# A change to a kernel

A Trainium2 kernel in Tile. Each change is traced through the code before it is run; then its result is given, and at the end why.

## The inputs

From the reference program:

~~~python
D_MODEL = 1024
BATCH = 1
SEQ = 2048
DEPTH = 1
BRANCH_WIDTH = D_MODEL // 2
NORM_EPS = 1e-6
RET_HEADS = 4
RET_DK = BRANCH_WIDTH // (2 * RET_HEADS)
RET_DV = BRANCH_WIDTH // RET_HEADS
RET_CHUNK = 128
ROPE_BASE = 10000.0
MAX_POS_OFFSET = 1024
GLA_HEADS = 4
GLA_DK = BRANCH_WIDTH // (2 * GLA_HEADS)
GLA_DV = BRANCH_WIDTH // GLA_HEADS
GLA_GATE_RANK = 16
GLA_GATE_NORMALIZER = 16.0
GLA_CHUNK = 64
SSD_HEAD_DIM = 64
SSD_HEADS = BRANCH_WIDTH // SSD_HEAD_DIM
SSD_GROUPS = 2
SSD_STATE = 128
SSD_CONV = 4
SSD_CHUNK = 128
SSD_CONV_CH = BRANCH_WIDTH + 2 * SSD_GROUPS * SSD_STATE
RWKV_HEAD_DIM = 64
RWKV_HEADS = BRANCH_WIDTH // RWKV_HEAD_DIM
RWKV_DECAY_RANK = 64
RWKV_ICL_RANK = 64
RWKV_SHIFT_WIDTH = 3 * BRANCH_WIDTH + RWKV_DECAY_RANK + RWKV_ICL_RANK
RWKV_LN_EPS = 64e-5
MEM_TOKENS = 256
MEM_HEADS = 4
MEM_HEAD_DIM = 64
MEM_WIDTH = MEM_HEADS * MEM_HEAD_DIM
N_BRANCHES = 5
IN_TOTAL = sum(IN_SIZES)
kernel_name = 'hybrid_ret_gla_ssd_rwkv7_mem'
~~~

The reference program's inputs, by name, type and shape:

~~~text
x: float32 [1, 2048, 1024]
mem: float32 [1, 256, 1024]
positions: int32 [1, 2048]
norm_g: float32 [1, 1024]
w_in: float32 [1, 1024, 12184]
gla_gk_w2: float32 [1, 16, 256]
gla_gk_b: float32 [1, 256]
gla_norm_g: float32 [1, 128]
ssd_conv_w: float32 [1, 4, 1024]
ssd_conv_b: float32 [1, 1024]
ssd_dt_bias: float32 [1, 8]
ssd_a_log: float32 [1, 8]
ssd_d: float32 [1, 8]
ssd_norm_g: float32 [1, 512]
rwkv_mu: float32 [1, 1664]
rwkv_w0: float32 [1, 512]
rwkv_w2: float32 [1, 64, 512]
rwkv_a0: float32 [1, 512]
rwkv_a2: float32 [1, 64, 512]
rwkv_k_k: float32 [1, 512]
rwkv_k_a: float32 [1, 512]
rwkv_r_k: float32 [1, 8, 64]
rwkv_ln_g: float32 [1, 512]
rwkv_ln_b: float32 [1, 512]
mem_norm_g: float32 [1, 1024]
w_mem_kv: float32 [1, 1024, 512]
w_up_ret: float32 [1, 512, 1024]
w_up_gla: float32 [1, 512, 1024]
w_up_ssd: float32 [1, 512, 1024]
w_up_rwkv: float32 [1, 512, 1024]
w_up_mem: float32 [1, 256, 1024]
w_out: float32 [1, 1024, 1024]
final_norm_g: float32 [1024]
~~~

## The kernel

This version passes the check below. Parts that the changes do not touch are left out, as marked.

~~~python
from contextlib import ExitStack
import numpy as np
import concourse.bass as bass
import concourse.tile as tile
from concourse import mybir
from concourse._compat import with_exitstack
F32 = mybir.dt.float32
F32R = mybir.dt.float32r
I32 = mybir.dt.int32
AF = mybir.ActivationFunctionType
ALU = mybir.AluOpType
AX = mybir.AxisListType
PSUM = bass.MemoryType.PSUM
P = 128
T = 512
SEQ = 2048
D = 1024
KT = D // P
EPS = 1e-6
RW_EPS = 64e-5
BETA = 0.5 * float(np.exp(-0.5))
LN2 = float(np.log(2.0))
_OFF = {}
_o = 0
for _n, _s in (("ret_q", 256), ("ret_k", 256), ("ret_v", 512), ("ret_g", 512),
               ("gla_q", 256), ("gla_k", 256), ("gla_v", 512), ("gla_gk", 16), ("gla_g", 512),
               ("ssd_xbc", 1024), ("ssd_dt", 8), ("ssd_z", 512),
               ("rwkv", 1664), ("rwkv_g", 512), ("mem_q", 256), ("gates", 5120)):
    _OFF[_n] = _o
    _o += _s
def _groups():
    g = {}
    cols = []
    def add(name, c):
        g[name] = len(cols)
        cols.append(np.asarray(c, np.int64))
    def nat(name, key, n):
        for i in range(n):
            add(f"{name}{i}", _OFF[key] + 128 * i + np.arange(128))
    half = np.concatenate([64 * h + 2 * np.arange(32) for h in range(4)])
    for nm in ("q", "k"):
        add(f"ret_{nm}A", _OFF[f"ret_{nm}"] + half)
        add(f"ret_{nm}B", _OFF[f"ret_{nm}"] + half + 1)
    nat("ret_g", "ret_g", 4)
    nat("gla_q", "gla_q", 2)
# ... lines 46 to 50 left out
    nat("rw_g", "rwkv_g", 4)
    nat("mem_q", "mem_q", 2)
    misc = np.full(128, -1, np.int64)
    misc[0:16] = _OFF["gla_gk"] + np.arange(16)
# ... lines 55 to 58 left out
GRP, GCOLS = _groups()
NG = len(GCOLS)
BR = {"ret": 0, "gla": 1, "ssd": 2, "rwkv": 3, "mem": 4}
BRK = {"ret": 4, "gla": 4, "ssd": 4, "rwkv": 4, "mem": 2}
_PCOL = {}
# ... lines 64 to 69 left out
NPAR = _pc
_CCOL = {}
# ... lines 72 to 77 left out
NCST = _cc
INV_FREQ = (
# ... lines 80 to 84 left out
def _constants():
    c = np.zeros((128, NCST), np.float32)
    def put(name, a):
        o, s = _CCOL[name]
        c[:, o:o + s] = a
# ... lines 90 to 94 left out
    put("tri", i[:, None] <= i[None, :])
    am = np.zeros((128, 128))
    s = i % 64
    am[:, :64] = s[:, None] < np.arange(64)[None, :]
    am[:, 64:] = s[:, None] <= np.arange(64)[None, :]
    put("am", am)
    lg = np.log(1.0 - 2.0 ** (-5.0 - np.arange(4)))
    diff = i[None, :] - i[:, None]
    dec = np.stack([np.where(diff >= 0, np.exp(np.minimum(lg[h] * diff, 0.0)), 0.0) * 0.125
                    for h in range(4)], 1)
    put("dec", dec.reshape(128, 512))
    hh = i // 64
    qd = np.stack([np.exp(lg[2 * p + hh][:, None] * (i[None, :] + 1.0)) for p in range(2)], 1)
    put("qd", qd.reshape(128, 256))
    put("kd", np.exp(lg[None, :] * (127.0 - i[:, None])) * 0.125)
    put("gC", np.stack([np.exp(lg[2 * p + hh] * 128.0) for p in range(2)], 1))
    inv = np.asarray([float.fromhex(v) for v in INV_FREQ.split()], np.float32)
    put("inv", np.tile(inv, 4)[:, None])
    rst = np.ones((128, 128))
    rst[:, ::64] = 0.0
    put("rst", rst)
    bd = ((i[:, None] // 64 == i[None, :] // 64) & (i[:, None] <= i[None, :])).astype(np.int32)
    return c, bd
class K:
    def __init__(self, ctx, tc, a, nsc, dbg):
        self.ctx, self.tc, self.nc, self.a, self.nsc, self.dbg = ctx, tc, tc.nc, a, nsc, dbg
        nc = self.nc
        self.cp = ctx.enter_context(tc.tile_pool(name="cp", bufs=1))
        self.xp = ctx.enter_context(tc.tile_pool(name="xp", bufs=1))
        self.wp = ctx.enter_context(tc.tile_pool(name="wp", bufs=2))
        self.sp = ctx.enter_context(tc.tile_pool(name="sp", bufs=1))
        self.dp = ctx.enter_context(tc.tile_pool(name="dp", bufs=2, space=bass.MemoryType.DRAM))
        self.pp = ctx.enter_context(tc.tile_pool(name="pp", bufs=1, space=PSUM))
        self.n = 0
        self.strict = True
        self.fq, self.bg = [], []
        par = self.cp.tile([P, NPAR], F32, name="par")
        nc.sync.dma_start(par, a["par"])
        self.p = {k: par[:, o:o + s] for k, (o, s) in _PCOL.items()}
        cst = self.cp.tile([P, NCST], F32, name="cst")
        self.c = {k: cst[:, o:o + s] for k, (o, s) in _CCOL.items()}
        mt = [self.s((P, 2, 256)) for k in range(KT // 2)]
        self.mt = [mt[k // 2][:, k % 2, :] for k in range(KT)]
        memT = a["memT"].rearrange("(k p) m -> k p m", p=P)
        for k in range(4):
            nc.sync.dma_start(self.mt[k], memT[k])
        self.wkv = [self.raw_w(a["wkv"][0])]
        for k in range(4, KT):
            nc.sync.dma_start(self.mt[k], memT[k])
        self.wkv.append(self.raw_w(a["wkv"][1]))
        nc.sync.dma_start(cst[:, 0:256], a["cst"][:, 0:256])
        self.x0 = [self.s() for _ in range(KT)]
        for k in range(KT):
            nc.sync.dma_start(self.x0[k], self.xsrc(0)(k))
        self.bd = self.cp.tile([P, P], I32, name="bd")
        self.w2a2 = self.cp.tile([P, 512], F32, name="w2a2")
        self.gkw2 = self.cp.tile([16, 256], F32, name="gkw2")
        self.dtab = self.cp.tile([P, 2, 8], F32, name="dtab")
        def raw2():
            self.wkv += [self.raw_w(a["wkv"][p]) for p in (2, 3)]
            nc.sync.dma_start(cst[:, 256:], a["cst"][:, 256:])
            nc.sync.dma_start(self.bd, a["bd"])
            nc.sync.dma_start(self.w2a2, a["w2a2"])
            nc.sync.dma_start(self.gkw2, a["gkw2"])
            nc.sync.dma_start(self.dtab, a["dtab"].partition_broadcast(P))
        self.raw2 = raw2
        dv = self.cp.tile([P, 96], F32, name="dv")
        self.dvn = 0
        def col(n):
            o = self.dvn
            self.dvn += n
            return dv[:, o:o + n]
        self.omu = col(13)
# ... lines 168 to 183 left out
        def const(name, v):
            t = col(1)
            nc.vector.memset(t, v)
            self.cv[name] = t
        const("one", 1.0)
        self.car_rw = self.cp.tile([P, 13], F32, name="car_rw")
        nc.vector.memset(self.car_rw, 0.0)
        self.car_ssd = self.cp.tile([P, 8, 3], F32, name="car_ssd")
# ... lines 192 to 196 left out
    def derive(self):
        nc = self.nc
        self.nega = self.cp.tile([P, 8], F32, name="nega")
        nc.scalar.activation(self.nega, self.dtab[:, 1, :], AF.Exp)
        nc.vector.tensor_scalar(self.nega, self.nega, -1.0, None, ALU.mult)
        self.ones_r = self.cp.tile([P, P], F32R, name="ones_r")
        b0 = self.c["bones"][:, 0:1]
        self.act(self.ones_r, b0.to_broadcast([P, P]), AF.Copy, bias=1.0, scale=0.0)
        self.bones_r = self.cp.tile([P, P], F32R, name="bones_r")
        nc.scalar.copy(self.bones_r, self.c["bones"])
        self.l1_r = self.cp.tile([P, P], F32R, name="l1_r")
        nc.scalar.copy(self.l1_r, self.c["l1"])
        self.half_r = self.cp.tile([P, 2, P], F32R, name="half_r")
# ... lines 210 to 213 left out
        self.bcen = self.cp.tile([P, P], F32R, name="bcen")
        self.stt(self.bcen, self.c["bones"], -1.0 / 64, self.c["ident"], ALU.mult, ALU.add)
    def state(self, tag, shape):
        bufs = {"Sret": 3, "Sgla": 3, "Sssd": 1, "Srw": 2}[tag]
        t = self.sp.tile(shape, F32, tag=tag, bufs=bufs, name=self.nm(tag))
        self.nc.vector.memset(t, 0.0)
        return t
    def newstate(self, tag, shape):
        bufs = {"Sret": 3, "Sgla": 3, "Sssd": 1, "Srw": 2}[tag]
        return self.sp.tile(shape, F32, tag=tag, bufs=bufs, name=self.nm(tag))
    def states(self, tag, carried, p, n):
        S = [carried[p]]
        for c in range(0, n - 1, 4):
            t = self.s((P, 4, P))
            S += [t[:, i, :] for i in range(min(4, n - 1 - c))]
        carried[p] = self.newstate(tag, [P, P])
        return S + [carried[p]]
    def nm(self, s):
        self.n += 1
        return f"{s}_{self.n}"
    NS = 42
    FILL = {"mem": (2, 0, 2, 2, 1, 1, 3, 3), "ret": (1, 3, 0), "late": (0, 0, 0, 0), "sys": (12, 3), "chain":
            (2, 3, 2, 1, 1, 2, 4, 3), "norm": 0, "ssd": (6, 0, 3, 4, 4), "gla": (3, 1, 2, 3, 1), "eng": (0, 1,
            0, 1, 0, 1, 0, 0, 1, 1, 1, 1, 1), "rope": (3, 3)}
    def s(self, shape=(P, T), dt=F32, tag="s", bufs=None):
        return self.sp.tile(list(shape), dt, tag=tag, bufs=bufs or K.NS, name=self.nm(tag))
    def ps(self, tag, shape=(P, T)):
        bufs = {"acc": 3, "br": 3, "y": 2}[tag]
        return self.pp.tile(list(shape), F32, tag=tag, bufs=bufs, name=self.nm(tag))
    def act(self, out, in_, f, bias=0.0, scale=1.0, **kw):
        self.nc.scalar.activation(out, in_, f, bias=bias, scale=scale, **kw)
    def tt(self, out, a, b, op):
        self.nc.vector.tensor_tensor(out, a, b, op)
    def stt(self, out, a, s, b, op0, op1):
        self.nc.vector.scalar_tensor_tensor(out, a, s, b, op0, op1)
    def mm(self, out, lhsT, rhs, start=True, stop=True, after=None):
        i = self.nc.tensor.matmul(out, lhsT=lhsT, rhs=rhs, start=start, stop=stop)
        if after is not None and not self.strict:
            self.order(i, after)
        self.last = i
        return i
    def order(self, i, after):
        self.tc.add_manual_dep(i.ins, after.ins.name, mybir.DependencyInfo(
            mybir.DependencyClass.NoSync, mybir.DependencyReason.SCHED_ONLY), reason="issue order")
    def tr(self, out, in_):
        self.nc.tensor.transpose(out, in_, self.c["ident"])
    def cumsum(self, out, x):
        for c in range(4):
            cs_ = slice(c * P, (c + 1) * P)
            self.nc.vector.tensor_tensor_scan(out[:, cs_], self.c["rst"], x[:, cs_], 0.0, ALU.mult, ALU.add)
    def rsqrt(self, out, v, t=None):
        nc = self.nc
        c = 0.703952253
        t = self.s(v.shape) if t is None else t
        nc.vector.tensor_scalar(out.bitcast(I32), v.bitcast(I32), -0.5, float(0x5F1FFFF9), ALU.mult, ALU.add)
        self.tt(t, out, out, ALU.mult)
        self.stt(t, t, -1.0, v, ALU.mult, ALU.mult)
        self.stt(out, t, 2.38924456, out, ALU.add, ALU.mult)
        self.tt(t, out, out, ALU.mult)
        self.stt(t, t, -0.5 * c ** 3, v, ALU.mult, ALU.mult)
        self.stt(out, t, 1.5 * c, out, ALU.add, ALU.mult)
    def rsq_from(self, out, ss, n, eps):
        v = self.s(ss.shape)
        self.nc.vector.tensor_scalar(v, ss, 1.0 / n, eps, ALU.mult, ALU.add)
        self.rsqrt(out, v)
    def rms_short(self, xs, n, eps, between=None):
        nc = self.nc
        m = xs[0].shape[1] // P
        st = self.ps("br")
        op = None
        for i, x in enumerate(xs):
            for c in range(m):
                mm = self.mm(st[:, c:c + 1], x[:, c * P:(c + 1) * P], self.c["ones"][:, 0:1], start=(op is None),
                             stop=(i == len(xs) - 1 and c == m - 1), after=op)
                op = op or mm
        if between:
            between()
        rs = self.s((P, 4), tag="rc", bufs=4)[:, :m]
        v = self.s((P, 4), tag="rc", bufs=4)[:, :m]
        nc.vector.tensor_scalar(v, st[:, :m], 1.0 / n, eps, ALU.mult, ALU.add)
        self.rsqrt(rs, v, self.s((P, 4), tag="rc", bufs=4)[:, :m])
        out = self.ps("br")
        for c in range(m):
            self.mm(out[:, c * P:(c + 1) * P], rs[:, c:c + 1].to_broadcast([P, P]), self.c["ident"])
        return out[:, :m * P]
    def pick(self, i):
        return (self.nc.gpsimd, self.nc.vector)[K.FILL["eng"][i]]
    def fill(self, n=1):
        for _ in range(n):
            if self.fq:
                self.fq.pop(0)()
            if self.bg:
                self.bg.pop(0)()
    def split(self, src, hi, lo, eng=None):
        self.nc.scalar.copy(hi, src)
        (eng or self.nc.gpsimd).tensor_tensor(lo, src, hi.bitcast(F32), ALU.subtract)
    def parts(self, x, eng=None):
        hi, lo = self.s(x.shape, F32R), self.s(x.shape, F32R)
        self.split(x, hi, lo, eng)
        return hi, lo
    def squares(self, y, scale=1.0, eng=None):
        sq = self.s(y.shape)
        self.act(sq, y, AF.Square, scale=scale)
        return self.parts(sq, eng)
    def msum(self, out, m, xs):
        for i, x in enumerate(xs):
            self.mm(out, m, x, start=(i == 0), stop=(i == len(xs) - 1))
    def raw_w(self, src, nk=KT):
        src = src.rearrange("p (k c) -> p k c", c=P)
        raws = []
        for k0 in range(0, nk, 4):
            n = min(4, nk - k0)
            raws.append(self.wp.tile([P, 4, P], F32, tag="wraw", bufs=4, name=self.nm("wr"))[:, :n, :])
            self.nc.sync.dma_start(raws[-1], src[:, k0:k0 + n, :])
        return raws
    def split_w(self, raw, own=None):
        if own:
            hi, lo = own
        else:
            n = raw.shape[1]
            hi = self.wp.tile([P, 4, P], F32R, tag="whi", bufs=4, name=self.nm("wh"))[:, :n, :]
            lo = self.wp.tile([P, 4, P], F32R, tag="wlo", bufs=4, name=self.nm("wl"))[:, :n, :]
        self.split(raw, hi, lo, self.nc.vector if own else None)
        return hi, lo
    def load_w(self, src, nk=KT, own=None):
        return [self.split_w(raw, own and [t[:, i] for t in own]) for i, raw in enumerate(self.raw_w(src, nk))]
    def mm3(self, out, w, x, nk, ks=None):
        for k in range(nk) if ks is None else ks:
            whi, wlo = w[k // 4]
            xhi, xlo = x(k)
            for i, (lhsT, rhs) in enumerate(((whi, xhi), (whi, xlo), (wlo, xhi))):
                self.mm(out, lhsT[:, k % 4, :], rhs, start=(k + i == 0), stop=(k == nk - 1 and i == 2))
    def proj(self, g, n=T, src=None, w=None, tag="acc"):
        w = w or self.load_w(self.a["wg"][GRP[g]] if src is None else src)
        ps = self.ps(tag)
        out = ps[:, :n]
        self.mm3(out, w, lambda k: self.xh[k], KT)
        return out
    def xhat_stats(self, src, n):
        acc, rs = [], []
        def unit(k):
            t = self.s((P, n))
            self.nc.sync.dma_start(t, src(k))
            self.act(t, t, AF.Square)
            if k:
                self.tt(acc[0], acc[0], t, ALU.add)
            else:
                acc.append(t)
            if k == KT - 1:
                acc.append(self.parts(acc[0], self.nc.vector))
        def fin():
            ss = self.ps("br")[:, :n]
            self.msum(ss, self.ones_r, acc[1])
            rs.append(self.s((P, n), tag="xrs", bufs=1))
            self.rsq_from(rs[0], ss, D, EPS)
        return rs, [lambda k=k: unit(k) for k in range(KT)] + [fin]
    def xhat_tiles(self):
        hi = self.xp.tile([P, KT, T], F32R, tag="xhi", name=self.nm("xhi"))
        lo = self.xp.tile([P, KT, T], F32R, tag="xlo", name=self.nm("xlo"))
        return [(hi[:, k, :], lo[:, k, :]) for k in range(KT)]
    def xhat_scale(self, t, k, rs):
        self.stt(t, t, self.p["norm_g"][:, k:k + 1], rs, ALU.mult, ALU.mult)
    def xhat_units(self, sc, rs):
        xh = self.xhat_tiles()
        def unit(k):
            t = self.s()
            self.nc.sync.dma_start(t, self.xsrc(sc)(k))
            self.xhat_scale(t, k, rs)
            self.split(t, *xh[k], self.nc.vector)
        return xh, [lambda k=k: unit(k) for k in range(KT)]
    def xsrc(self, sc):
        x = self.a["xT"].rearrange("(k p) t -> k p t", p=P)
        return lambda k: x[k][:, sc * T:(sc + 1) * T]
    def silu2(self, z):
        th = self.s()
        self.act(th, z, AF.Tanh, scale=0.5)
        o = self.s()
        self.stt(o, th, 1.0, z, ALU.add, ALU.mult)
        return o
    def o_split(self, o, eng=None):
        hi = self.s(dt=F32R)
        lo = self.s(dt=F32R)
        self.split(o, hi, lo, eng)
        return hi, lo
    def mem_setup(self, pk):
        nc = self.nc
        self.kmd = self.dp.tile([P, 2, 256], F32, name="kmd", bufs=1)
        self.vmd = self.dp.tile([P, 2, 4, 64], F32, name="vmd", bufs=1)
# ... lines 402 to 417 left out
    def mem(self, sc):
        nc = self.nc
        res = []
        km, vm = self.s((P, 2, 256)), self.s((P, 2, 4, 64))
        nc.sync.dma_start(km, self.kmd)
        nc.sync.dma_start(vm, self.vmd)
        q, pT = [], []
        def query(p, ps=None):
            ps = self.proj(f"mem_q{p}") if ps is None else ps
            t = self.s()
            self.act(t, ps, AF.Copy, scale=0.125)
            q.append(t)
            pT.append([self.s() for _ in range(4)])
        def probs(p, c2, h):
# ... lines 432 to 436 left out
            mx = self.s((P, 2), tag="sm", bufs=8)
            nc.vector.tensor_reduce(mx, sps.rearrange("p (i m) -> p i m", i=2), AX.X, ALU.max, negate=True)
            e = self.s()
            sm = self.s((P, 2), tag="sm", bufs=8)
            for i in range(2):
                self.act(e[:, i * 256:(i + 1) * 256], sps[:, i * 256:(i + 1) * 256], AF.Exp,
                         bias=mx[:, i:i + 1], accum_out=sm[:, i:i + 1])
            rc = self.s((P, 2), tag="sm", bufs=8)
            nc.vector.reciprocal(rc, sm)
            e3 = e.rearrange("p (i m) -> p i m", i=2)
            self.tt(e3, e3, rc.unsqueeze(2).to_broadcast([P, 2, 256]), ALU.mult)
            return e
        def turn(p, c2, h, e):
            tp = self.ps("br")
            for j in range(4):
                self.tr(tp[:, j * P:(j + 1) * P], e[:, j * P:(j + 1) * P])
            t4 = tp.rearrange("p (i m t) -> p i m t", i=2, m=2)
            for m in range(2):
                o4 = pT[p][2 * h + m][:, c2 * 256:(c2 + 1) * 256].rearrange("p (i t) -> p i t", i=2)
                nc.any.tensor_copy(out=o4, in_=t4[:, :, m, :])
        def out(p):
            op = self.ps("y")
            for c in range(4):
                for h in range(2):
                    for m in range(2):
                        self.mm(op[64 * h:64 * h + 64, c * P:(c + 1) * P], vm[:, m, 2 * p + h, :],
                                pT[p][2 * h + m][:, c * P:(c + 1) * P], start=(m == 0), stop=(m == 1))
            o = self.s()
            nc.vector.tensor_copy(o, op)
            if self.dbg:
                nc.sync.dma_start(self.a["dbg_mem"][p * P:(p + 1) * P, sc * T:(sc + 1) * T], o)
            res.append(self.o_split(o))
        blocks = [(p, c2, h) for p in range(2) for c2 in range(2) for h in range(2)]
        if sc:
            query(0)
            query(1)
        else:
            w = [self.load_w(self.a["wg"][GRP[f"mem_q{p}"]]) for p in range(2)]
            qs = [self.ps("acc") for _ in range(2)]
            for k in range(KT):
                for p in range(2):
                    self.mm3(qs[p], w[p], lambda k: self.xh[k], KT, (k,))
            for p in range(2):
                query(p, qs[p])
        e = probs(*blocks[0])
        for i, b in enumerate(blocks):
            nxt = probs(*blocks[i + 1]) if i < 7 else None
            self.fill(K.FILL["mem"][i])
            turn(*b, e)
            if i == min(K.FILL["rope"][sc > 0], 6):
                self.tables = self.rope_tables(sc)
            if i == 4:
                out(0)
            e = nxt
        out(1)
        return res
    def rope_tables(self, sc):
        nc = self.nc
        pi = self.s(dt=I32)
        nc.sync.dma_start(pi, self.a["pos"][:, sc * T:(sc + 1) * T].partition_broadcast(P))
        ang = self.s()
        nc.vector.tensor_copy(ang, pi)
        nc.vector.tensor_scalar(ang, ang, self.c["inv"], None, ALU.mult)
        MAG = 12582912.0
        C1 = 6.28125
        C2 = float(np.float32(2 * np.pi - 6.28125))
        C2 = float(np.float32(int(C2 * 2 ** 22) / 2 ** 22))
        C3 = float(np.float32(2 * np.pi - 6.28125 - C2))
        PI = float(np.nextafter(np.float32(np.pi), np.float32(0)))
        outs = []
        for off, sh in ((0.0, 0.0), (0.25, float(np.pi / 2))):
            k = self.s()
            nc.vector.tensor_scalar(k, ang, float(1 / (2 * np.pi)), off, ALU.mult, ALU.add)
            nc.vector.tensor_scalar(k, k, MAG, MAG, ALU.add, ALU.subtract)
            r = self.s()
            self.stt(r, k, -C1, ang, ALU.mult, ALU.add)
            self.stt(r, k, -C2, r, ALU.mult, ALU.add)
            self.stt(r, k, -C3, r, ALU.mult, ALU.add)
            if sh:
                nc.vector.tensor_scalar(r, r, sh, None, ALU.add)
            nc.vector.tensor_scalar(r, r, PI, -PI, ALU.min, ALU.max)
            o = self.s()
            self.act(o, r, AF.Sin)
            outs.append(o)
        return outs
    def rope(self, nmq, sn, cs):
        nc = self.nc
        st = [self.s() for _ in range(2)]
        A = self.proj(f"ret_{nmq}A")
        B = self.proj(f"ret_{nmq}B")
        for i in range(2):
            t1, t2, o = self.s(), self.s(), self.s()
            if i == 0:
                self.tt(t1, A, cs, ALU.mult)
                self.tt(t2, B, sn, ALU.mult)
                nc.gpsimd.tensor_tensor(o, t1, t2, ALU.subtract)
            else:
                self.tt(t1, B, cs, ALU.mult)
                self.tt(t2, A, sn, ALU.mult)
                nc.gpsimd.tensor_tensor(o, t1, t2, ALU.add)
            for h in range(4):
                r = 64 * (h % 2) + 32 * i
                nc.sync.dma_start(st[h // 2][r:r + 32, :], o[32 * h:32 * h + 32, :])
        return st
    def v_tok(self, key):
        ps = [self.ps("acc") for _ in range(3)] + [self.ps("y")]
        for k in range(KT):
            (hi, lo), = self.load_w(self.a["wv_" + key][k], 4)
            whi, wlo = (t.rearrange("p h d -> p (h d)") for t in (hi, lo))
            xhi, xlo = self.xh[k]
            for c in range(4):
                cs_ = slice(c * P, (c + 1) * P)
                self.mm(ps[c], xhi[:, cs_], whi, start=(k == 0), stop=False)
                self.mm(ps[c], xhi[:, cs_], wlo, start=False, stop=False)
                self.mm(ps[c], xlo[:, cs_], whi, start=False, stop=(k == KT - 1))
        vs = []
        for c in range(4):
            v = self.s()
            nc_copy = (self.nc.scalar.copy, self.nc.vector.tensor_copy)[c % 2]
            nc_copy(v, ps[c])
            vs.append(v)
        return vs
    def finish(self, sc, key, h, y, sq, n_rms, gain, sg):
        ss = self.ps("br")
        self.msum(ss, self.ones_r, sq)
        rs = self.s()
        self.rsq_from(rs, ss, n_rms, EPS)
        o = self.s()
        self.stt(o, y, gain, rs, ALU.mult, ALU.mult)
        o2 = self.s()
        self.stt(o2, o, 0.5, sg, ALU.mult, ALU.mult)
        if self.dbg:
            self.nc.sync.dma_start(self.a["dbg_" + key][h * P:(h + 1) * P, sc * T:(sc + 1) * T], o2)
        return self.o_split(o2, self.pick(4))
    def finish_pair(self, sc, key, p, ys, gain, fills):
        sqs = [self.squares(y) for y in ys]
        sgs = []
        res = []
        for j in range(2):
            sgs.append(self.silu2(self.proj(f"{key}_g{2 * p + j}")))
            self.fill(fills)
        for j in range(2):
            res.append(self.finish(sc, key, 2 * p + j, ys[j], sqs[j], 128, gain, sgs[j]))
        return res
    def ret(self, sc):
# ... lines 582 to 585 left out
        V = self.v_tok("ret")
        res = []
        for p in range(2):
# ... lines 589 to 605 left out
            S = self.states("Sret", self.S_ret, p, 4)
# ... lines 607 to 634 left out
    def gla(self, sc):
# ... lines 636 to 638 left out
        V = self.v_tok("gla")
# ... lines 640 to 666 left out
        for p in range(2):
            e = es[p]
            qp = self.proj(f"gla_q{p}")
            q1, q4 = self.s(), self.s()
            self.stt(q1, qp, 0.125, e[0], ALU.mult, ALU.mult)
            self.stt(q4, qp, 0.125, e[3], ALU.mult, ALU.mult)
            kp = self.proj(f"gla_k{p}")
            k1, k3 = self.s(), self.s()
            self.tt(k1, kp, e[1], ALU.mult)
# ... lines 676 to 689 left out
            S = self.states("Sgla", self.S_gla, p, 8)
# ... lines 691 to 721 left out
    def misc(self, sc):
        nc = self.nc
        ps = self.proj("misc")
        self.mis = self.s((40, T))
        nc.scalar.copy(self.mis, ps[0:40, :])
    def steps_dt(self):
# ... lines 728 to 742 left out
        nc.vector.tensor_scalar(eq, um, 0.0, None, ALU.is_equal)
        nc.vector.tensor_scalar(um, um, 1e-30, None, ALU.max)
        nc.vector.reciprocal(um, um)
        self.tt(l, l, um, ALU.mult)
        self.tt(l, l, eq, ALU.add)
        self.tt(l, l, ax, ALU.mult)
        dt, la = m(), m()
        self.stt(dt, x, 0.0, l, ALU.max, ALU.add)
        self.tt(la, dt, self.nega.unsqueeze(1).to_broadcast([P, 4, 8]), ALU.mult)
        lhi = self.s((P, 4, 8), F32R, tag="dr", bufs=2).bitcast(F32)
# ... lines 753 to 756 left out
    def conv(self, sc, g):
        nc = self.nc
        ps = self.proj(f"ssd_x{g}")
        u = self.s((P, T + 4), tag="u", bufs=2)
        nc.gpsimd.tensor_copy(u[:, 0:3], self.car_ssd[:, g, :])
# ... lines 762 to 773 left out
    def ssd(self, sc):
# ... lines 775 to 783 left out
        def steps(c):
            out = []
            for g in range(2):
                out.append([])
                for part in (lhi, llo):
                    tl = self.s((P, 4, P), F32R)
                    nc.gpsimd.tensor_tensor(tl, tri.unsqueeze(1).to_broadcast([P, 4, P]),
                                            part[:, c, 4 * g:4 * g + 4].unsqueeze(2).to_broadcast([P, 4, P]),
                                            ALU.mult)
                    out[g].append(tl.rearrange("p h t -> p (h t)"))
            return out
        nxt = steps(0)
        for c in range(4):
# ... lines 797 to 800 left out
            S = self.S_ssd
# ... lines 802 to 862 left out
        def out(g):
            ss = self.ps("br")
            self.msum(ss, self.ones_r, sq[g])
            rs = self.s()
            self.rsq_from(rs, ss, 256, 4 * EPS)
            for p in (2 * g, 2 * g + 1):
                o = self.s()
                self.stt(o, yz[p], self.p["ssd_g"][:, p:p + 1], rs, ALU.mult, ALU.mult)
                if self.dbg:
                    nc.sync.dma_start(self.a["dbg_ssd"][p * P:(p + 1) * P, sc * T:(sc + 1) * T], o)
                res.append(self.o_split(o))
        for p in range(4):
            self.stt(yi[p], xs[p], self.p["d_skip"][:, p:p + 1], yi[p], ALU.mult, ALU.add)
            sz = self.silu2(self.proj(f"ssd_z{p}"))
            t = self.s()
            self.tt(t, yi[p], sz, ALU.mult)
# ... lines 879 to 881 left out
            if p % 2 == 0:
                sq.append(t2)
            else:
                self.pick(11).tensor_tensor(t2, t2, sq[p // 2], ALU.add)
                sq[p // 2] = self.parts(t2, self.pick(12))
# ... lines 887 to 891 left out
    def shift(self, gi):
        nc = self.nc
        ps = self.proj(f"rw{gi}")
        u = self.s((P, T + 4), tag="u", bufs=2)
        nc.gpsimd.tensor_copy(u[:, 2:3], self.car_rw[:, gi:gi + 1])
        self.act(u[:, 3:T + 3], ps, AF.Copy)
        nc.gpsimd.tensor_copy(self.car_rw[:, gi:gi + 1], u[:, T + 2:T + 3])
        o = self.s()
        self.act(o, ps, AF.Copy, scale=self.omu[:, gi:gi + 1])
        self.stt(o, u[:, 2:T + 2], self.p["mu"][:, gi:gi + 1], o, ALU.mult, ALU.add)
        return o
    def rwkv_prep(self, wa, pairs):
        nc = self.nc
        v3 = lambda t: t.rearrange("p (c t) -> p c t", t=64)
        AR, KB = [], []
        gC = self.s((P, 4, 8), tag="gC", bufs=2)
        self.bvd = self.dp.tile([4, P, T], F32, name=self.nm("bvd"), tag="bvd")
        self.vtd = self.dp.tile([T, 4, P], F32, name=self.nm("vtd"), tag="vtd")
        late = None
        for i, p in enumerate(pairs):
            cs_ = slice(p * P, (p + 1) * P)
            pc = slice(p, p + 1)
# ... lines 914 to 942 left out
            v = self.s()
            nc.vector.tensor_scalar(v, ss, 1e-24, None, ALU.max)
            m = self.s()
            self.rsqrt(m, v)
# ... lines 947 to 964 left out
            def late(p=p, rk=rk, v=v):
# ... lines 966 to 968 left out
                self.tt(bv, bps, v, ALU.mult)
                nc.sync.dma_start(self.bvd[p], bv)
                tp = self.ps("br")
                for c in range(4):
                    self.tr(tp[:, c * P:(c + 1) * P], v[:, c * P:(c + 1) * P])
                vt = self.s()
                nc.scalar.copy(vt, tp)
                nc.sync.dma_start(self.vtd[:, p, :].rearrange("(c r) d -> r c d", r=P),
                                  vt.rearrange("p (c d) -> p c d", d=P))
        self.fill(K.FILL["late"][3])
        late()
        return AR, KB, gC
    def rwkv_sys(self, AR, KB):
# ... lines 982 to 1004 left out
        X = self.s((P, 32, 32), tag="blk", bufs=3)
# ... lines 1006 to 1026 left out
        def lower(i, after=None):
            zp = self.ps("br")
            zs = self.s((P, 8, 32), tag="zs", bufs=2)
            for q in range(2):
                r1 = slice(64 * q, 64 * q + 32)
                r2 = slice(64 * q + 32, 64 * q + 64)
                for j in range(8):
                    self.mm(zp[r2, j * 32:j * 32 + 32], Ab[i][r1, j, 32:64], T11[r1, :, i * 8 + j], after=after)
                nc.vector.tensor_copy(zs[r2], zp[r2, 0:256].rearrange("p (j t) -> p j t", t=32))
            return zp, zs
        def corner(i, zp, zs):
            for q in range(2):
                r1 = slice(64 * q, 64 * q + 32)
                r2 = slice(64 * q + 32, 64 * q + 64)
                for j in range(8):
                    self.mm(zp[r1, 256 + j * 32:256 + j * 32 + 32], zs[r2, j, :], Ab[i][r2, j, 32:64])
                nc.scalar.copy(Ab[i][r1, :, 32:64], zp[r1, 256:512].rearrange("p (j t) -> p j t", t=32))
        self.fill(K.FILL["sys"][1])
        z = lower(0, self.last)
        for i in range(4):
            nxt = lower(i + 1) if i < 3 else None
            corner(i, *z)
            z = nxt
        return Ab
    def rwkv_chain(self, AR, KB, gC, Tt):
        nc = self.nc
        am = self.c["am"]
        Y = [self.s((P, 4, 128)) for _ in range(4)]
# ... lines 1055 to 1057 left out
        BV = []
        for p in range(4):
            b = self.s()
            nc.sync.dma_start(b, self.bvd[p])
            BV.append(b)
        for c in range(8):
            S = self.S_rw
            f, c4 = c // 4, c % 4
            UV = self.s((P, 8, 64))
            nc.sync.dma_start(UV[0:64], self.vtd[c * 64:c * 64 + 64, :, :].rearrange("t p (q d) -> t (p q) d", q=2))
            As = []
            for q in range(2):
# ... lines 1070 to 1092 left out
            for p, q, h, r in heads:
                i = self.mm(ys[r, p * 64:p * 64 + 64], S[r, p, :], AR[p][f][r, c4, 1, :], start=(p == 0), stop=False,
                            after=op[q])
                op[q] = op[q] or i
            Rs = self.s((P, 4, 64), tag="rs", bufs=4)
            self.tt(Rs, R2, d4(ru[:, 0:256]), ALU.add)
# ... lines 1099 to 1113 left out
            nc.vector.tensor_copy(Y[c // 2][:, :, (c % 2) * 64:(c % 2) * 64 + 64], d4(ys[:, 0:256]))
            if c % 2 == 0 and c:
                self.rwkv_norm(c // 2 - 1, Y[c // 2 - 1], BV)
            elif c == 1:
# ... lines 1118 to 1136 left out
    def rwkv_fin(self, sc, BV, sg):
        nc = self.nc
        self.fill(99)
        res = []
        for p in range(4):
            o = self.s()
            self.stt(o, BV[p], 0.5, sg[p], ALU.mult, ALU.mult)
            if self.dbg:
                nc.sync.dma_start(self.a["dbg_rwkv"][p * P:(p + 1) * P, sc * T:(sc + 1) * T], o)
            res.append(self.o_split(o, self.pick(5)))
        return res
    def rwkv(self, sc):
        sg = []
        g = [lambda p=p: sg.append(self.silu2(self.proj(f"rw_g{p}"))) for p in range(4)]
        self.fq += g
        wa = self.shift(12)
        self.nc.scalar.activation(wa[0:64, :], wa[0:64, :], AF.Tanh)
        AR, KB, gC = self.rwkv_prep(wa, range(4))
        Tt = self.rwkv_sys(AR, KB)
        BV = self.rwkv_chain(AR, KB, gC, Tt)
        self.fill(99)
        self.misc(sc)
        self.bm = [self.conv(sc, 4 + g) for g in range(2)]
        return self.rwkv_fin(sc, BV, sg)
    def gate_units(self, key, o, eng=None):
        nc = self.nc
        nk = BRK[key]
        first = self.merged is None
        if first:
            self.merged = [None] * KT
        merged = self.merged
        us = []
        for d in range(KT):
            th = []
            def gate(d=d, th=th):
                g = self.proj(f"gate{8 * BR[key] + d}")
                t = self.s()
                self.act(t, g, AF.Tanh, scale=0.5)
                th.append(t)
            def up(d=d, th=th):
                w = self.load_w(self.a["wu_" + key][d], nk)
                ps = self.ps("acc")
                self.mm3(ps, w, lambda k: o[k], nk)
                t = th[0]
                if first:
                    m = self.xp.tile([P, T], F32, tag=f"mg{d}", name=self.nm("mg"))
                    merged[d] = m
                    self.stt(m, t, 1.0, ps, ALU.add, ALU.mult)
                else:
                    self.stt(t, t, 1.0, ps, ALU.add, ALU.mult)
                    (eng or self.pick({"ret": 0, "rwkv": 1, "ssd": 2, "gla": 3}[key])).tensor_tensor(
                        merged[d], merged[d], t, ALU.add)
            us.append((gate, up))
        return us
    @staticmethod
    def inter(us):
        g, u = [a for a, _ in us], [b for _, b in us]
        out = g[:2]
        for i in range(len(us)):
            out.append(u[i])
            out += g[i + 2:i + 3]
        return out
    def half_split(self, m):
        hi, lo = self.s(dt=F32R), self.s(dt=F32R)
        self.act(hi, m, AF.Copy, scale=0.5)
        self.stt(lo, m, 0.5, hi.bitcast(F32), ALU.mult, ALU.subtract)
        return hi, lo
    def out_units(self, sc, hl, last):
        nc = self.nc
        xT = self.a["xT"].rearrange("(k p) t -> k p t", p=P)
        oT = self.a["outT"].rearrange("(k p) t -> k p t", p=P)
        ts = slice(sc * T, (sc + 1) * T)
        ys, accs = [None] * KT, [None]
        kept = {}
        if last:
            wk = [self.xp.tile([P, KT, T], F32R, tag=t, name=self.nm(t)) for t in ("xhi", "xlo")]
        def keep(d):
            i = 2 * (d - KT + 4)
            kept[d] = self.load_w(self.a["wo"][d], own=[t[:, i:i + 2, :].rearrange("p k (n c) -> p k n c", c=P)
                                                        for t in wk])
        def unit(d, cut, joint=True):
            w = kept.get(d) or self.load_w(self.a["wo"][d])
            ps = self.ps("acc")[:, cut]
            self.mm3(ps, w, lambda k: [t[:, cut] for t in hl[k]], KT)
            if ys[d] is None:
                ys[d] = self.s()
                nc.sync.dma_start(ys[d], xT[d][:, ts])
            x = ys[d][:, cut]
            self.tt(x, x, ps, ALU.add)
            sq = self.s()[:, cut]
            self.act(sq, x, AF.Square)
            if d == 0:
                accs[0] = sq
            elif joint:
                nc.vector.tensor_tensor(accs[0][:, cut], accs[0][:, cut], sq, ALU.add)
            self.act(x, x, AF.Copy, scale=self.p["fin_g"][:, d:d + 1])
            return sq
        def fin(cut, sq=None):
            if last:
                n = sq.shape[1]
                rp = self.rms_short([accs[0][:, cut], sq], D, EPS)
                rs = self.s()[:, :n]
                nc.scalar.copy(rs, rp)
            else:
                ss = self.ps("br")
                self.msum(ss, self.ones_r, self.parts(accs[0], nc.vector))
                rp = rs = self.s()
                self.rsq_from(rs, ss, D, EPS)
            for d in range(KT):
                y = ys[d][:, cut]
                if last and d % 3 == 2:
                    nc.gpsimd.tensor_tensor(y, y, rs, ALU.mult)
                else:
                    self.tt(y, y, rp, ALU.mult)
                nc.sync.dma_start(oT[d][:, ts][:, cut], y)
        def end(cut):
            for d in range(KT - 4, KT):
                sq = unit(d, cut, d < KT - 1)
            fin(cut, sq)
        full = slice(0, T)
        if not last:
            return [lambda d=d: unit(d, full) for d in range(KT)] + [lambda: fin(full)]
        return ([f for d in range(KT - 4) for f in (lambda d=d: unit(d, full), lambda d=d: keep(d + KT - 4))]
                + [lambda h=h: end(h) for h in (slice(0, T // 2), slice(T // 2, T))])
    def start(self):
        nc = self.nc
        g = self.p["mem_g"]
        xm = []
        def mem_split(k):
            hl = self.s((P, 2, 256), F32R)
            hi, lo = hl[:, 0, :], hl[:, 1, :]
            self.act(hi, self.mt[k], AF.Copy, scale=g[:, k:k + 1])
            self.stt(lo, self.mt[k], g[:, k:k + 1], hi.bitcast(F32), ALU.mult, ALU.subtract)
            xm.append((hi, lo))
        def product(p):
            self.xh = xm
            w[p] = w[p] or [self.split_w(r) for r in self.wkv[p]]
            return self.proj(None, 256, w=w[p], tag="acc" if p < 2 else "y")
        w = [None] * 4
        for k in range(4):
            mem_split(k)
        w[0] = [self.split_w(r) for r in self.wkv[0]]
        for k in range(4, KT):
            mem_split(k)
        w[1] = [self.split_w(r) for r in self.wkv[1]]
        pk = [product(p) for p in range(2)]
        acc = self.s()
        for k in range(KT):
            t = self.s() if k else acc
            self.act(t, self.x0[k], AF.Square)
            if k:
                self.tt(acc, acc, t, ALU.add)
            m = self.mt[k]
            self.act(m, m, AF.Square)
            if k:
                self.tt(self.mt[0], self.mt[0], m, ALU.add)
        self.raw2()
        rs = self.rms_short([acc], D, EPS, lambda: pk.append(product(2)))
        pk.append(product(3))
        xh = self.xhat_tiles()
        for k in range(KT + 1):
            if k < KT:
                self.xhat_scale(self.x0[k], k, rs)
                nc.scalar.copy(xh[k][0], self.x0[k])
            if k:
                hi, lo = xh[k - 1]
                (nc.gpsimd if k % 3 == 2 else nc.vector).tensor_tensor(lo, self.x0[k - 1], hi.bitcast(F32), ALU.subtract)
        return xh, pk
    def start2(self, xh, pk):
        self.strict = False
        self.mem_setup(pk)
        self.xh = xh
        self.derive()
    def run(self):
        for sc in range(self.nsc):
            last = sc + 1 == self.nsc
            self.merged = None
            o = self.mem(sc)
            self.fill(99)
            for key, nxt in (("mem", "ret"), ("ret", "rwkv"), ("rwkv", "ssd"), ("ssd", "gla")):
                us = self.gate_units(key, o)
                self.fq += self.inter(us)
                if nxt == "ssd" and not last:
                    rs, self.bg = self.xhat_stats(self.xsrc(sc + 1), T)
                o = getattr(self, nxt)(sc)
# ... lines 1322 to 1325 left out
            self.bg = []
            us = self.gate_units("gla", o, self.nc.vector if last else None)
            for gate, _ in us:
                gate()
# ... lines 1330 to 1341 left out
def hybrid_kernel(ctx: ExitStack, tc: tile.TileContext, args, nsc=SEQ // T, dbg=False):
    E = mybir.EngineType
    with tc.manual_schedule(engines={E.SP, E.Activation, E.DVE, E.Pool, E.PE}):
        k = K(ctx, tc, args, nsc, dbg)
        st = k.start()
    k.start2(*st)
    k.run()
def _layout(inputs):
# ... lines 1350 to 1354 left out
    def tiles(w):
        k, c = w.shape
        return np.ascontiguousarray(
            w.reshape(k // P, P, c // P, P).transpose(2, 1, 0, 3).reshape(c // P, P, (k // P) * P))
    w = np.concatenate([g["w_in"][0], np.zeros((D, 1), np.float32)], 1)
    a["wg"] = tiles(w[:, np.concatenate(GCOLS)])
    a["wkv"] = tiles(g["w_mem_kv"][0])
    for key in ("ret", "gla"):
        o = _OFF[key + "_v"]
        a["wv_" + key] = np.ascontiguousarray(g["w_in"][0][:, o:o + 512].reshape(KT, P, 512))
    for key in BR:
        a["wu_" + key] = tiles(g["w_up_" + key][0])
    a["wo"] = tiles(g["w_out"][0])
    par = np.zeros((P, NPAR), np.float32)
    def put(name, v):
        o, s = _PCOL[name]
        par[:, o:o + s] = v
# ... lines 1372 to 1395 left out
def kernel(**inputs):
# ... lines 1397 to 1400 left out
    for name, v in _layout(inputs).items():
        arrays[f"in_{name}_dram"] = v
        args[name] = nc.dram_tensor(f"in_{name}_dram", v.shape, mybir.dt.from_np(v.dtype),
                                    kind="ExternalInput").ap()
    args["outT"] = nc.dram_tensor("out_0_dram", (D, SEQ), F32, kind="ExternalOutput").ap()
# ... lines 1406 to 1410 left out
~~~

## The check

Each version is built for the chip and then run in the instruction-level simulator with its race detector on. The run must end, and the outputs must be finite and agree with the reference within bounds. A version can fail by a data race, a semaphore race, a deadlock, NaN or inf, wrong values, a read of memory that it has not written, or a refusal by the build. The simulator fills memory that was never written with NaN and refuses most reads of bytes that still belong to an earlier tile. Tile gives a tile its slot at its first write; tiles of one tag take their slots in the order in which the code first writes them, while other ready work may be reordered; a deadlock over slots is found when the kernel is built. The race detector takes semaphore waits and drains, with what follows from them, as order. Queue order serves between TensorE's matmuls and transposes, except in the row-tile case below; on another engine it does not order a compute instruction's write after an earlier compute instruction's read, whatever the distance. It also counts as data races, when nothing orders them, two engines on one PSUM bank and 32-partition quadrant, reads included; two matmuls from different row tiles of one tiling mode into one bank and quadrant; and two Pool instructions in which different Q7 cores both read or both write the same 16 partitions, the cores being counted from each operand's start partition. A wait on an engine's compute instruction covers its earlier compute instructions. Most reads of SBUF or PSUM bytes last written under another tensor's name are refused, padding included.

## Change 1, to the kernel above

~~~diff
--- before.py
+++ after.py
@@ -128,6 +128,7 @@
         self.n = 0
         self.strict = True
         self.fq, self.bg = [], []
+        self.kept_w, self.store_w = {}, []
         par = self.cp.tile([P, NPAR], F32, name="par")
         nc.sync.dma_start(par, a["par"])
         self.p = {k: par[:, o:o + s] for k, (o, s) in _PCOL.items()}
@@ -326,25 +327,54 @@
             raws.append(self.wp.tile([P, 4, P], F32, tag="wraw", bufs=4, name=self.nm("wr"))[:, :n, :])
             self.nc.sync.dma_start(raws[-1], src[:, k0:k0 + n, :])
         return raws
-    def split_w(self, raw, own=None):
-        if own:
-            hi, lo = own
-        else:
-            n = raw.shape[1]
-            hi = self.wp.tile([P, 4, P], F32R, tag="whi", bufs=4, name=self.nm("wh"))[:, :n, :]
-            lo = self.wp.tile([P, 4, P], F32R, tag="wlo", bufs=4, name=self.nm("wl"))[:, :n, :]
-        self.split(raw, hi, lo, self.nc.vector if own else None)
-        return hi, lo
-    def load_w(self, src, nk=KT, own=None):
-        return [self.split_w(raw, own and [t[:, i] for t in own]) for i, raw in enumerate(self.raw_w(src, nk))]
+    def pair_w(self, n):
+        t = self.wp.tile([P, 2, 4, P], F32R, tag="wt", bufs=4, name=self.nm("wt"))
+        return t[:, :, :n, :]
+    def split_w(self, raw):
+        t = self.pair_w(raw.shape[1])
+        self.split(raw, t[:, 0], t[:, 1])
+        return t
+    @staticmethod
+    def halves(t):
+        return t[:, 0], t[:, 1]
+    def load_w(self, key, nk=KT, own=None):
+        name, i = key
+        if key in self.kept_w:
+            out = []
+            for k0, d in self.kept_w[key]:
+                n = d.shape[2]
+                t = [x[:, k0 // 4] for x in own] if own else self.pair_w(n)
+                if own:
+                    for j in range(2):
+                        self.nc.sync.dma_start(t[j].bitcast(F32), d[:, j])
+                else:
+                    self.nc.sync.dma_start(t.bitcast(F32), d)
+                    t = self.halves(t)
+                out.append(t)
+            return out
+        raws = self.raw_w(self.a[name][i], nk)
+        self.flush_w(2 - len(raws))
+        kept, out = [], []
+        for j, raw in enumerate(raws):
+            t = self.split_w(raw)
+            d = self.dp.tile([P, 2, raw.shape[1], P], F32, name=self.nm("kw"), tag=f"kw_{name}_{i}_{j}", bufs=1)
+            self.store_w.append((d, t))
+            kept.append((4 * j, d))
+            out.append(self.halves(t))
+        self.kept_w[key] = kept
+        return out
+    def flush_w(self, n=0):
+        while len(self.store_w) > max(n, 0):
+            d, t = self.store_w.pop(0)
+            self.nc.sync.dma_start(d, t.bitcast(F32))
     def mm3(self, out, w, x, nk, ks=None):
         for k in range(nk) if ks is None else ks:
             whi, wlo = w[k // 4]
             xhi, xlo = x(k)
             for i, (lhsT, rhs) in enumerate(((whi, xhi), (whi, xlo), (wlo, xhi))):
                 self.mm(out, lhsT[:, k % 4, :], rhs, start=(k + i == 0), stop=(k == nk - 1 and i == 2))
-    def proj(self, g, n=T, src=None, w=None, tag="acc"):
-        w = w or self.load_w(self.a["wg"][GRP[g]] if src is None else src)
+    def proj(self, g, n=T, w=None, tag="acc"):
+        w = w or self.load_w(("wg", GRP[g]))
         ps = self.ps(tag)
         out = ps[:, :n]
         self.mm3(out, w, lambda k: self.xh[k], KT)
@@ -471,7 +501,7 @@
             query(0)
             query(1)
         else:
-            w = [self.load_w(self.a["wg"][GRP[f"mem_q{p}"]]) for p in range(2)]
+            w = [self.load_w(("wg", GRP[f"mem_q{p}"])) for p in range(2)]
             qs = [self.ps("acc") for _ in range(2)]
             for k in range(KT):
                 for p in range(2):
@@ -541,7 +571,7 @@
     def v_tok(self, key):
         ps = [self.ps("acc") for _ in range(3)] + [self.ps("y")]
         for k in range(KT):
-            (hi, lo), = self.load_w(self.a["wv_" + key][k], 4)
+            (hi, lo), = self.load_w(("wv_" + key, k), 4)
             whi, wlo = (t.rearrange("p h d -> p (h d)") for t in (hi, lo))
             xhi, xlo = self.xh[k]
             for c in range(4):
@@ -1174,7 +1204,7 @@
                 self.act(t, g, AF.Tanh, scale=0.5)
                 th.append(t)
             def up(d=d, th=th):
-                w = self.load_w(self.a["wu_" + key][d], nk)
+                w = self.load_w(("wu_" + key, d), nk)
                 ps = self.ps("acc")
                 self.mm3(ps, w, lambda k: o[k], nk)
                 t = th[0]
@@ -1212,10 +1242,10 @@
             wk = [self.xp.tile([P, KT, T], F32R, tag=t, name=self.nm(t)) for t in ("xhi", "xlo")]
         def keep(d):
             i = 2 * (d - KT + 4)
-            kept[d] = self.load_w(self.a["wo"][d], own=[t[:, i:i + 2, :].rearrange("p k (n c) -> p k n c", c=P)
+            kept[d] = self.load_w(("wo", d), own=[t[:, i:i + 2, :].rearrange("p k (n c) -> p k n c", c=P)
                                                         for t in wk])
         def unit(d, cut, joint=True):
-            w = kept.get(d) or self.load_w(self.a["wo"][d])
+            w = kept.get(d) or self.load_w(("wo", d))
             ps = self.ps("acc")[:, cut]
             self.mm3(ps, w, lambda k: [t[:, cut] for t in hl[k]], KT)
             if ys[d] is None:
@@ -1270,15 +1300,15 @@
             xm.append((hi, lo))
         def product(p):
             self.xh = xm
-            w[p] = w[p] or [self.split_w(r) for r in self.wkv[p]]
+            w[p] = w[p] or [self.halves(self.split_w(r)) for r in self.wkv[p]]
             return self.proj(None, 256, w=w[p], tag="acc" if p < 2 else "y")
         w = [None] * 4
         for k in range(4):
             mem_split(k)
-        w[0] = [self.split_w(r) for r in self.wkv[0]]
+        w[0] = [self.halves(self.split_w(r)) for r in self.wkv[0]]
         for k in range(4, KT):
             mem_split(k)
-        w[1] = [self.split_w(r) for r in self.wkv[1]]
+        w[1] = [self.halves(self.split_w(r)) for r in self.wkv[1]]
         pk = [product(p) for p in range(2)]
         acc = self.s()
         for k in range(KT):
~~~

### Trace

1. The hunks, in order.
 - `__init__` adds `kept_w` and `store_w`, which are Python containers.
 - Tags `whi` and `wlo` (4 bufs each) become one tag `wt`, shape `[P, 2, 4, P]` F32R, 4 bufs. `split_w` writes its two halves.
 - `load_w` takes a key. The first time it loads, splits, makes a DRAM tile `kw_{name}_{i}_{j}` (bufs=1) and queues a store in `store_w`. Later it loads hi and lo from that DRAM tile.
 - `flush_w` issues queued stores. `proj` loses `src`.
 - The callers `mem`, `v_tok`, `up`, `keep` and `unit` pass keys. `product` and `start` wrap `split_w` in `halves`.

2. Space. Before: 4 x 2048 bytes for `whi` plus 4 x 2048 for `wlo`, which is 16384 bytes per partition. After: one `wt` tile is 2 x 4 x 128 x 4 = 4096 bytes, times 4 = 16384. SBUF is unchanged and the new DRAM tiles sit in HBM.

3. Shapes. For nk=8, `raw_w` gives two raws of n=4; each `wt` view is [P, 2, 4, P] and `d` is [P, 2, 4, P]. For the mem branch nk=2, so n=2 and both are [P, 2, 2, P]. `n = d.shape[2]` recovers 4 or 2. On the `own` path, `x[:, k0 // 4]` with k0 = 0 and 4 picks index 0 and 1 of [P, 2, 4, P], and `d[:, j]` is [P, 4, P]. These agree. Both DMA sides are float32 through `bitcast(F32)`, so no cast is asked of the SP queue, where the Trainium skill allows casting only from GpSimd.

4. Engine of the split. `split` on a `wt` half uses ScalarE for hi and GpSimd for lo, all SBUF. The former VectorE choice for `own` goes, because the own path is now DMA only on a repeat key. If a key with `own` were new, `own` would be ignored and ordinary tiles returned; `wo` is not new by the last trip, since `nsc` defaults to 4 and `unit` has loaded every `wo` key in trip 0's output units.

5. Could the delayed stores deadlock the four `wt` slots in first-time loads? Take nk=8 loads A, B, C.
 - A: `flush_w(2 - 2)` finds nothing; t1 and t2 are split and queued.
 - B: raws are loaded, `flush_w(0)` stores t1 and t2, then t3 and t4 are split and queued.
 - C: `flush_w(0)` stores t3 and t4; t5 takes t1's slot, whose store and matmuls are already in the code.
 For nk=4 (one raw) `flush_w(1)` leaves one entry and the append makes two. Tile j then needs the slot of tile j-4, stored by the time of load j-2. In `mem` with sc=0, two loads are open together: t1..t4, and the second load has stored t1 and t2. The slots cycle.

6. Repeat loads do not flush: the branch `if key in self.kept_w:` returns before `self.flush_w(2 - len(raws))`. Could a pending tile block a repeat load? Suppose two tiles are queued when trip 1 starts `query(0)` and `query(1)`: these take two free slots, then may want the two pending ones. The stores would come later in the code, but they depend only on finished splits, and ready work of another tag may move ahead. No cycle is shown. Where trip 0's output units run is in lines left out of `run`, so the exact interleaving cannot be formed.

7. Order between store and reload for an ordinary key. Take ("wg", GRP["mem_q0"]): loaded and queued in trip 0, stored by the `mem_q1` load through `flush_w(0)`. Trip 1 reads the same DRAM tile object `d`; Tile tracks the write-read pair and makes the semaphore. Reading under the same name as written, this one is sound.

8. Who writes the DRAM tile of the last new key? The calls of `flush_w` are to be listed. The diff prints its definition `def flush_w(self, n=0):` and one call, `self.flush_w(2 - len(raws))`, inside the first-time branch. Lines left out are not touched by the diff, and `flush_w` is a new name, so no unseen line calls it. The default `n=0` is never used.

9. Run the queue to its end. Each key is first loaded in trip 0's work: `wg` groups, `wv_ret`, `wv_gla`, `wu_*`, and `wo` 0..7 from `[lambda d=d: unit(d, full) for d in range(KT)]`. With `up` for gla preceding the output that needs its merged result, the `wo` units come last: d=6 queues two entries; d=7 loads raws, `flush_w(0)` stores d=6's two, then queues `kw_wo_7_0` and `kw_wo_7_1`. `self.kept_w[("wo", 7)]` is set at once. After that every key is in `kept_w`, so the first-time branch is never entered again and `store_w` keeps two entries to the end of the build.

10. Does the argument depend on which key is last? Whatever the hidden order, some key is the last to be new; the loop `while len(self.store_w) > max(n, 0)` runs before its append, so its stores are never issued. Every key is used on each of the four trips, so the last new key is read again.

11. Follow the read. The output units of trip 1 call `unit(7, full)`: `kept` is empty, `load_w(("wo", 7))` takes the repeat branch and runs `self.nc.sync.dma_start(t.bitcast(F32), d)` for `kw_wo_7_0`. No instruction has written that tile. The last trip does likewise through `keep(7)`, into the xhi/xlo tiles. The bytes are unwritten memory. If the read went through, NaN weights would reach `ps` in `unit`, and then the outputs.

12. Remaining places. In `start`, `w[p]` lists of `halves` pairs unpack in `mm3` as `whi, wlo = w[k // 4]`, and these tiles are not queued, so they free after their matmuls. `wraw` keeps 4 bufs with two raws per load. `v_tok` unpacks a one-entry list of pairs and rearranges [P, 4, P] halves, as needed.

13. Weighing: the missing final flush is certain on every schedule. It appears as a read of never written DRAM, ahead of any NaN in an output. A builder refusal over an unwritten tile or a slot deadlock is possible but not shown by the printed lines. The forecast is failure by a read of memory never written.

Verdict before the run: it reads memory that it has not written, or goes out of bounds (chance of passing: 4 in 100).

### Result

The version produced NaN or inf.

~~~text
NonfiniteError: kw_1928_8860 has 131072 nan elements, 100%
~~~

## Trying a fix

Steps 8 to 11 found this fault. In the message, kw_1928_8860 is a `kw` DRAM tile, and 131072 = 128 x 2 x 4 x 128 is all of it. A repair must issue pending stores before any reload; the repeat branch is where every reload passes.

~~~diff
--- before.py
+++ after.py
@@ -341,4 +341,5 @@
         name, i = key
         if key in self.kept_w:
+            self.flush_w()
             out = []
             for k0, d in self.kept_w[key]:
~~~

Every reload now comes after all queued stores in the code, so its DRAM tile has a writer that Tile can order before the read. At most two stores are pending, and later repeat loads find an empty list. No tile or byte is added. The remaining risk is a second fault in the reload path, such as the `own` views in the last trip, hidden by the NaN; the printed lines show none. Chance of passing: 86 in 100.

The patched version passed the check.

The pass confirms that the queued stores had to be issued before the reload; the patched version was not run on a chip. The patch cures the fault. It gives up some delay: on a repeat load, up to two stores go ahead of the reload in the code. A flush beside `self.merged = None` would likely also serve, untested. "Later repeat loads find an empty list" holds only where no new key was loaded in between. "Before any reload" is stricter than needed: each queued store must come before the first reload of its own tile, and a reload of another tile may precede it.

## Why change 1 failed

The rule: a DRAM tile needs its write in the program before its first read, and an entry in a Python list is no instruction. `self.kept_w[key] = kept` marks a key as stored while its stores still sit in `store_w`. Before the change, every `load_w` went back to the input tensors through `raw_w`, so no weight load depended on a store.

A chip would be harmed too: the store is absent from the program, so the weights would be whatever HBM held (not run).

The trace in hindsight. Steps 8 to 11 decided it: the single call of `flush_w`, the queue left with two entries, and the repeat read. The cause is the real one. Step 9's choice of `wo` 7, with units in "trip 0's work", rested on left-out lines of `run`, as did step 4's placing of them; step 10 made the argument hold for any last key. Step 12's "two raws per load" does not hold for nk=4 or nk=2, where `raw_w` gives one raw. Step 6 left a slot deadlock open; none was found when the version was built. Step 13's doubt about a builder refusal is settled likewise. Its forecast and the verdict named a read of memory not written; the fault is that one, but the run reported it as NaN in a `kw` tile. The 4096 and 16384 bytes recompute, and so do the two entries that a first-time load leaves queued.

To carry over. When a change caches data through a delayed store and marks the entry as kept at once, run the queue to its end: list every call that drains it and check that each entry, the last ones included, is stored before its own first reload.
